# A change to a kernel

A Trainium2 kernel in Tile. Each change is traced through the code before it is run; then its result is given, and at the end why.

## The inputs

From the reference program:

~~~python
D_MODEL = 1024
BATCH = 1
SEQ = 256
DEPTH = 2
N_MIXERS = 2
N_FOX = (DEPTH + 1) // 2
N_HGRN = DEPTH // 2
FOX_HEADS = 16
FOX_HEAD_DIM = D_MODEL // FOX_HEADS
FOX_BLOCK_Q = 128
HGRN_EXPAND = 128
HGRN_HEADS = D_MODEL // HGRN_EXPAND
HGRN_CHUNK = 64
D_FF = ((8 * D_MODEL // 3 + 127) // 128) * 128
N_SUB = 3
EPS = 1e-6
kernel_name = "fox_hgrn2_macaron_adaln_hybrid"
_drawn_inputs = setup_inputs
def setup_inputs(seed: int = 0) -> dict:
    key = jax.random.key(seed)
    ks = jax.random.split(key, 16)
    D, F = D_MODEL, D_FF
    return {
        "x": _normal(ks[0], (BATCH, SEQ, D), 1.0),
        "c": _normal(ks[1], (BATCH, D), 1.0),
        "ada_w": _normal(ks[2], (DEPTH, D, N_SUB * 3 * D), D ** -0.5),
        "ada_b": _normal(ks[3], (DEPTH, N_SUB * 3 * D), 0.02),
        "norm_g": 1.0 + _normal(ks[4], (DEPTH, N_SUB, D), 0.02),
        "ffn_w_up": _normal(ks[5], (DEPTH, 2, D, 2 * F), D ** -0.5),
        "ffn_w_down": _normal(ks[6], (DEPTH, 2, F, D), F ** -0.5),
        "fox_w_in": _normal(ks[7], (N_FOX, D, 4 * D + FOX_HEADS), D ** -0.5),
        "fox_b_f": 2.0 + _normal(ks[8], (N_FOX, FOX_HEADS), 0.5),
        "fox_w_out": _normal(ks[9], (N_FOX, D, D), D ** -0.5),
        "hgrn_w_in": _normal(ks[10], (N_HGRN, D, 4 * D), D ** -0.5),
        "hgrn_norm_g": 1.0 + _normal(ks[11], (N_HGRN, D), 0.02),
        "hgrn_w_out": _normal(ks[12], (N_HGRN, D, D), D ** -0.5),
        "hgrn_lb_logits": _normal(ks[13], (DEPTH, D), 0.5),
        "final_norm_g": 1.0 + _normal(ks[14], (D,), 0.02),
    }
def setup_inputs(seed=0):
    import zlib
    import numpy as np
    out = dict(_drawn_inputs(seed))
    spreads = {}
    factors = {}
    for name, (base, spread) in spreads.items():
        noise = np.random.default_rng([zlib.crc32(name.encode()), seed]).standard_normal(out[name].shape)
        drawn = base * np.exp(spread * noise) if base else spread * noise
        out[name] = __import__('jax').numpy.asarray(drawn.astype(out[name].dtype))
    for name, factor in factors.items():
        out[name] = (out[name] * factor).astype(out[name].dtype)
    return out
~~~

## The kernel

This version passes the check below. Parts that the changes do not touch are left out, as marked.

~~~python
import math
from contextlib import ExitStack
import numpy as np
import concourse.bacc as bacc
import concourse.bass as bass
import concourse.tile as tile
from concourse import mybir
from concourse.bass_utils import run_bass_kernel_spmd
F32 = mybir.dt.float32
F32R = mybir.dt.float32r
BF16 = mybir.dt.bfloat16
I32 = mybir.dt.int32
AF = mybir.ActivationFunctionType
ALU = mybir.AluOpType
AX = mybir.AxisListType
P = 128
S = 256
D = 1024
KC = D // P
FF = 2816
NF = FF // P
NSUB = 3
EPS = 1e-6
FH, FD = 16, 64
HH = 8
LEV = [64, 32, 16, 8, 4, 2, 1]
NEG = -1e30
RAW_BUFS = 7
SPLIT_AHEAD = 2
SUM_LAG = 40
FOLD = (3, 2)
SW_LAG = 20
def shape_constants():
    i = np.arange(P)
    ident = np.eye(P, dtype=np.float32)
    causal = np.where(i[None, :] > i[:, None], np.float32(NEG), np.float32(0)).astype(np.float32)
    lcross = (i[:, None] > i[None, :]).astype(np.float32)
    rcross = (i[:, None] <= i[None, :]).astype(np.float32)
    tl = []
    masks = np.zeros((P, len(LEV), 64), np.int32)
    for li, b in enumerate(LEV):
        T = np.zeros((P, P), np.float32)
        for t in range(P):
            g0 = t // (2 * b) * (2 * b)
            mid = g0 + b
            if t >= mid:
                T[mid:t + 1, t] = 1
            else:
                T[t + 1:mid, t] = 1
        tl.append(T)
        for c in range(64):
            g, r = divmod(c, b)
            masks[g * 2 * b:g * 2 * b + b, li, c] = 1
    sel4 = np.zeros((P, 4), np.float32)
    sel1 = np.zeros((P, 1), np.float32)
    for j in range(4):
        sel4[32 * j, j] = 1
        sel1[32 * j, 0] = 1
    selq = np.zeros((P, 16), np.float32)
    for h in range(16):
        selq[h, h] = -8
        selq[64 + h, h] = -8
    consts = np.concatenate([ident, causal, sel4, selq, sel1], axis=1)
    tmat = np.concatenate([lcross] + tl + [rcross], axis=1)
    return (np.ascontiguousarray(consts), np.ascontiguousarray(tmat),
            np.ascontiguousarray(masks.reshape(P, -1)))
class Trunk:
    def __init__(self, ctx, tc, a, out, subs, final):
        self.tc = tc
        self.nc = tc.nc
        self.a = a
        self.out = out
        self.subs = subs
        self.final = final
        pool = lambda n, b, **k: ctx.enter_context(tc.tile_pool(name=n, bufs=b, **k))
        self.cp = pool("const", 1)
        self.rawp = pool("raw", RAW_BUFS)
        self.wp = pool("wh", SPLIT_AHEAD + 1)
        self.wk = pool("work", 2)
        self.mm = pool("mm", 3, space=bass.MemoryType.PSUM)
        self.aux = pool("aux", 5, space=bass.MemoryType.PSUM)
        self.now = 0
        self.active = []
        self.waiting = []
        self.done = set()
        self.max_active = 2
    def bank(self, name):
        return self.aux.tile([P, 512], F32, tag="aux", name=name)
    def acc(self, name):
        return self.mm.tile([P, 512], F32, tag="mm", name=name)
    def w(self, name):
        return self.wk.tile([P, S], F32, tag="w", name=name, bufs=8)
    def side(self, key, gen, urgent=False):
        self.done.discard(key)
        if urgent:
            self.active.append([self.now, key, gen, True])
        else:
            self.waiting.append((key, gen))
    def advance(self, task):
        try:
            lag = next(task[2])
            task[0] = self.now + lag
        except StopIteration:
            self.active.remove(task)
            self.done.add(task[1])
    def refill(self):
        while self.waiting and sum(not t[3] for t in self.active) < self.max_active:
            key, gen = self.waiting.pop(0)
            self.active.append([self.now, key, gen, False])
    def tick(self, n=1):
        for _ in range(n):
            self.now += 1
            self.pump()
            self.refill()
            for t in list(self.active):
                if t[0] <= self.now:
                    self.advance(t)
    def drain(self, keys):
        while True:
            self.refill()
            left = [t for t in self.active if t[1] in keys]
            if not left:
                pend = [x for x in self.waiting if x[0] in keys]
                if not pend:
                    return
                self.waiting.remove(pend[0])
                self.active.append([self.now, pend[0][0], pend[0][1], False])
                continue
            t = min(self.active, key=lambda t: t[0])
            self.now = max(self.now, t[0])
            self.advance(t)
    def plan(self):
        items = []
        subs = self.subs
        def ada(n, parts):
            l, s = divmod(n, NSUB)
            return [("ada", (l, s, part, k)) for part in parts for k in range(KC)]
        later = []
        for n in subs[1:]:
            later += ada(n, (0, 1, 2))
        quota = {0: 24, 1: 24, 2: 36, 3: 36}
        for pos, n in enumerate(subs):
            l, s = divmod(n, NSUB)
            kind = "ffn" if s != 1 else ("fox" if l == 0 else "hgrn")
            main = []
# ... lines 146 to 168 left out
            if pos == 0:
                items += ada(n, (1, 0))
                extra = ada(n, (2,))
            take = quota.get(n, 0) if len(subs) == 6 else 24
            must = 0
            if pos + 1 < len(subs):
                l1, s1 = divmod(subs[pos + 1], NSUB)
                must = sum(1 for it in later if it[1][:2] == (l1, s1))
            take = max(take, must)
            extra += later[:take]
            later = later[take:]
            ne, nm = len(extra), len(main)
            head = 0 if pos == 0 else 4
            span = max(nm - 8 - head, 1)
            if len(subs) == 1:
                span = 15
            k = 0
            for q, wt in enumerate(main):
                items.append(wt)
                while k < ne and (k + 1) * span <= (q + 1 - head) * ne:
                    items.append(extra[k])
                    k += 1
            items += extra[k:]
        self.items = items
        self.raw_at = (0, 0)
        self.raw_queue = []
        self.n_split = 0
        self.splitting = None
        self.raws = {}
        self.ready = {}
        self.main = [i for i, it in enumerate(items) if it[0] != "ada"]
        self.mpos = -1
        self.ada_acc = None
        self.fold_of = {}
    def wsrc(self, kind, p):
        a = self.a
        r = lambda t: t.rearrange("(k p) f -> p k f", p=P)
        if kind == "ada":
            l, s, part, k = p
            c0 = (s * 3 + part) * D
            return [(None, r(a["ada_w"][l])[:, k:k + 1, c0:c0 + D])], (1, D)
        if kind == "up":
            f, j = p
            w = r(a["ffn_w_up"][f // 2, f % 2])
            return [(slice(0, P), w[:, :, j * P:(j + 1) * P]),
                    (slice(P, 2 * P), w[:, :, FF + j * P:FF + (j + 1) * P])], (KC, 256)
        if kind == "down":
            f, m, n, k0, k1 = p
            w = r(a["ffn_w_down"][f // 2, f % 2])
            return [(None, w[:, k0:k1, m * P:(m + n) * P])], (k1 - k0, n * P)
        base = {"foxq": 0, "foxk": D, "foxv": 2 * D, "foxg": 3 * D, "foxf": 4 * D,
                "hgq": 0, "hgf": D, "hgv": 2 * D, "hgg": 3 * D, "foxo": 0, "hgo": 0}[kind]
        src = {"foxo": "fox_w_out", "hgo": "hgrn_w_out"}.get(kind)
        src = src or ("fox_w_in" if kind[:3] == "fox" else "hgrn_w_in")
        w = r(a[src][0])
        if kind == "foxf":
            return [(None, w[:, :, base:base + FH])], (KC, FH)
        if kind in ("foxv", "hgv"):
            h, kh = p
            return [(None, w[:, kh * 4:kh * 4 + 4, base + h * 512:base + h * 512 + 512])], (4, 512)
        j, = p
        return [(None, w[:, :, base + j * 256:base + (j + 1) * 256])], (KC, 256)
    def emit_raw(self):
        i, half = self.raw_at
        kind, p = self.items[i]
        srcs, (k, c) = self.wsrc(kind, p)
        t = self.rawp.tile([P, 1024], F32, tag="raw", name=f"raw{i}_{half}")
        if len(srcs) == 2:
            v = t.rearrange("p (k c) -> p k c", c=P)
            self.nc.sync.dma_start(v, srcs[half][1])
            last = half == 1
        else:
            n = max(1, 1024 // c)
            k0, k1 = half * n, min(k, half * n + n)
            v = t[:, :(k1 - k0) * c].rearrange("p (k c) -> p k c", c=c)
            self.nc.sync.dma_start(v, srcs[0][1][:, k0:k1, :])
            last = k1 == k
        self.raws.setdefault(i, []).append(v)
        self.raw_queue.append((i, half))
        self.raw_at = (i + 1, 0) if last else (i, half + 1)
    def take_raw(self):
        while len(self.raw_queue) < RAW_BUFS and self.raw_at[0] < len(self.items):
            self.emit_raw()
        i, half = self.raw_queue.pop(0)
        return self.raws[i][half]
    def pieces(self, i):
        kind, p = self.items[i]
        k, c = self.wsrc(kind, p)[1]
        if kind == "up":
            return [(slice(0, KC), slice(0, P)), (slice(0, KC), slice(P, 2 * P))]
        n = max(1, 1024 // c)
        return [(slice(k0, min(k, k0 + n)), slice(0, c)) for k0 in range(0, k, n)]
    def split_gen(self, i):
        nc = self.nc
        kind, p = self.items[i]
        if kind == "ada":
            self.ada_step(p, self.take_raw()[:, 0, :])
            yield
            return
        k, c = self.wsrc(kind, p)[1]
        if kind == "foxf":
            raw = self.take_raw()
            wf = []
            for tag in ("wh", "wl"):
                t = self.wp.tile([P, 2048], F32R, tag=tag, name=f"{tag}{i}")
                nc.gpsimd.memset(t[:, :KC * 80].bitcast(F32), 0.0)
                wf.append(t[:, :KC * 80].rearrange("p (k c) -> p k c", c=80))
            wh, wl = wf
            for o in (0, 64):
                nc.scalar.copy(wh[:, :, o:o + FH], raw)
                nc.vector.tensor_tensor(wl[:, :, o:o + FH], raw, wh[:, :, o:o + FH].bitcast(F32), ALU.subtract)
            self.ready[i] = (kind, wh, wl, None)
            return
        t = self.wp.tile([P, 2048], F32R, tag="wh", name=f"wh{i}")
        wh = t[:, :k * c].rearrange("p (k c) -> p k c", c=c)
        tl = self.wp.tile([P, 2048], F32R, tag="wl", name=f"wl{i}")
        wl = tl[:, :k * c].rearrange("p (k c) -> p k c", c=c)
        fold = i in self.fold_of
        ac = self.wk.tile([P, S], F32, tag="swacc", name="swacc", bufs=1) if fold else None
        for ks, cs in self.pieces(i):
            raw = self.take_raw()
            nc.scalar.copy(wh[:, ks, cs], raw)
            nc.vector.tensor_tensor(wl[:, ks, cs], raw, wh[:, ks, cs].bitcast(F32), ALU.subtract)
            yield
            if fold:
                sh = self.mod(*self.fold_of[i], "shift")
                for q, kk in enumerate(range(ks.start, ks.stop)):
                    if kk == 0:
                        nc.vector.tensor_scalar(ac[:, cs], raw[:, q, :], sh[:, 0:1], None, ALU.mult)
                    else:
                        nc.vector.scalar_tensor_tensor(ac[:, cs], raw[:, q, :], sh[:, kk:kk + 1], ac[:, cs],
                                                       ALU.mult, ALU.add)
                    if q % 3 == 2:
                        yield
        sw = None
        if fold:
            sw = self.wk.tile([P, 2], F32, tag="sw", name="sw", bufs=4)
            self.side(("sw", i), self.sw_task(ac, sw), True)
        self.ready[i] = (kind, wh, wl, (sw, i))
    def sw_task(self, ac, sw):
        nc = self.nc
        yield SW_LAG
        ps = self.bank("swps")
        for cc in range(2):
            nc.tensor.matmul(ps[:, cc:cc + 1], ac[:, cc * P:(cc + 1) * P], self.ones[:, 0:1],
                             start=(cc == 0), stop=True, skip_group_check=True)
        nc.vector.tensor_copy(sw, ps[:, 0:2])
    def split_step(self):
        if self.splitting is None:
            self.splitting = self.split_gen(self.n_split)
        try:
            next(self.splitting)
        except StopIteration:
            self.splitting = None
            self.n_split += 1
    def step_items(self, n):
        goal = self.n_split + n
        while self.n_split < goal:
            self.split_step()
    def pump(self):
        last = self.main[min(self.mpos + SPLIT_AHEAD, len(self.main) - 1)]
        if self.n_split <= last:
            self.split_step()
    def weights(self, kind):
        self.mpos += 1
        i = self.main[self.mpos]
        while self.n_split <= i:
            self.split_step()
        kd, wh, wl, sw = self.ready.pop(i)
        assert kd == kind, (kd, kind)
        return wh, wl, sw
    def ada_step(self, p, raw):
        nc = self.nc
        l, s, part, k = p
        if k == 0:
            self.ada_acc = self.wk.tile([P, D], F32, tag="adaacc", name=f"adaacc{l}{s}{part}", bufs=1)
            nc.vector.tensor_scalar(self.ada_acc, raw, self.cond[:, k:k + 1], None, ALU.mult)
        else:
            nc.vector.scalar_tensor_tensor(self.ada_acc, raw, self.cond[:, k:k + 1], self.ada_acc, ALU.mult, ALU.add)
        if k == KC - 1:
            self.side(("ada", l, s, part), self.ada_finish(l, s, part, self.ada_acc), True)
    def ada_finish(self, l, s, part, total):
        nc = self.nc
        yield SUM_LAG
        ps = self.bank("adaps")
        for c in range(8):
            nc.tensor.matmul(ps[:, c:c + 1], total[:, c * P:(c + 1) * P], self.ones[:, 0:1],
                             start=(c == 0), stop=True, skip_group_check=True)
        mod = self.wk.tile([P, 8], F32, tag=f"mod{part}", name=f"mod{l}{s}{part}", bufs=3)
        nc.vector.tensor_tensor(mod, ps[:, :8], self.adab[:, l * 72 + (s * 3 + part) * 8:][:, :8], ALU.add)
        self.set_mods(l, s, part, mod)
    def mod(self, l, s, what):
        if (l, s, what) not in self.mods:
            self.drain({("ada", l, s, ("shift", "gs", "gate").index(what))})
        return self.mods[(l, s, what)]
    def set_mods(self, l, s, part, mod):
        nc = self.nc
        if part == 0:
            self.mods[(l, s, "shift")] = mod
        elif part == 1:
            gs = self.wk.tile([P, 8], F32, tag="gs", name=f"gs{l}{s}", bufs=3)
            o = (l * 3 + s) * 8
            nc.vector.scalar_tensor_tensor(gs, mod, 1.0, self.vec[:, o:o + 8], ALU.add, ALU.mult)
            self.mods[(l, s, "gs")] = gs
        else:
            if s != 1:
                nc.vector.tensor_scalar(mod, mod, 0.5, None, ALU.mult)
            self.mods[(l, s, "gate")] = mod
    def setup(self):
        nc, cp, a = self.nc, self.cp, self.a
        big = cp.tile([P, 11264], F32, tag="big", name="startbig")
        xt = [big[:, t * D:(t + 1) * D] for t in range(2)]
        abr = big[:72, 2048:2304].rearrange("p (l c) -> p l c", l=2)
        tm = big[:, 2304:3456]
        rows = big[:80, 3456:3584]
        crow = big[:8, 3584:3712]
        self.ident = cp.tile([P, P], F32, name="ident")
        cst = cp.tile([P, 149], F32, name="cst")
        warm = self.w("warm")
        nc.gpsimd.memset(warm[:, 0:1], 0.0)
        nc.scalar.activation(warm[:, 1:2], warm[:, 0:1], AF.Silu)
        nc.sync.dma_start(crow, a["c"].rearrange("b (r p) -> (b r) p", p=P))
        nc.sync.dma_start(self.ident, a["consts"][:, 0:P])
        self.mods = {}
        self.plan()
        r = lambda t: t.rearrange("(r p) -> r p", p=P)
        small = [(rows[0:48, :], a["norm_g"].rearrange("l s (r p) -> (l s r) p", p=P)),
                 (cst, a["consts"][:, P:]),
                 (abr, a["ada_b"].rearrange("l (r p) -> r l p", p=P)),
                 (xt[0], a["x"][0, 0:P, :]),
                 (xt[1], a["x"][0, P:2 * P, :]),
                 (rows[48:56, :], a["hgrn_norm_g"].rearrange("l (r p) -> (l r) p", p=P)),
                 (rows[56:72, :], a["hgrn_lb_logits"].rearrange("l (r p) -> (l r) p", p=P)),
                 (rows[72:80, :], r(a["final_norm_g"]))]
        while len(self.raw_queue) < RAW_BUFS:
            self.emit_raw()
            for dst, src in small[:2]:
                nc.sync.dma_start(dst, src)
            small = small[2:]
        self.ones = cp.tile([P, P], F32, name="ones")
        nc.vector.memset(self.ones, 1.0)
        self.sel4 = cst[:, 128:132]
        self.selq = cst[:, 132:148]
        self.sel1 = cst[:, 148:149]
        self.mhalf = cp.tile([P, 2], F32, name="mhalf")
        nc.gpsimd.memset(self.mhalf, -0.5)
        self.zero = cp.tile([P, S], F32, name="zero")
        nc.gpsimd.memset(self.zero, 0.0)
        self.tm = cp.tile([P, 1152], F32R, name="tm")
        self.identb = cp.tile([P, P], BF16, name="identb")
        self.maskb = cp.tile([P, P], BF16, name="maskb")
        self.hbuf = [cp.tile([P, KC, 512], F32R, name=f"hbuf{i}") for i in range(2)]
        self.bf = cp.tile([P, 1], F32, name="bf")
        self.lmask = cp.tile([P, len(LEV), 64], I32, name="lmask")
        pv = self.bank("pv")
        nc.tensor.transpose(pv[:, :8], crow, self.ident[:8, :8])
        self.cond = cp.tile([P, 8], F32, name="cond")
        nc.scalar.activation(self.cond, pv[:, :8], AF.Silu)
        n_head = self.main[0]
        while self.n_split < 4:
            self.split_step()
        pr = self.bank("pr")
        nc.tensor.transpose(pr[:, :80], rows, self.ident[:80, :80])
        self.vec = cp.tile([P, 80], F32, name="vec")
        nc.vector.tensor_copy(self.vec, pr[:, :80])
        pa = self.bank("pa")
        for l in range(2):
            nc.tensor.transpose(pa[:, l * 72:(l + 1) * 72], abr[:, l, :], self.ident[:72, :72])
        self.adab = cp.tile([P, 144], F32, name="adab")
        nc.vector.tensor_copy(self.adab, pa[:, :144])
        self.x = cp.tile([P, KC, S], F32, name="x")
        self.sq = None
        self.fold = None
        self.closing = False
        for k in range(KC):
            px = self.bank("px")
            for t in range(2):
                nc.tensor.transpose(px[:, t * P:(t + 1) * P], xt[t][:, k * P:(k + 1) * P], self.ident)
            nc.scalar.copy(self.x[:, k, :], px[:, :S])
            self.x_ready(k)
            if k % 2 == 1:
                self.step_items(1)
        l, s = divmod(self.subs[0], NSUB)
        self.step_items(1)
        r = self.rstd()
        self.step_items(2)
        self.rb = self.spread(r)
        self.step_items(1)
        gs = self.mod(l, s, "gs")
        us = []
        for k in range(KC):
            us.append(self.w("u"))
            nc.vector.scalar_tensor_tensor(us[k], self.x[:, k, :], gs[:, k:k + 1], self.rb, ALU.mult, ALU.mult)
            if k % 2 == 1 and self.n_split < n_head:
                self.step_items(1)
        while self.n_split < n_head:
            self.split_step()
        self.mod(l, s, "shift")
        self.split_step()
        for k in range(KC):
# ... lines 469 to 482 left out
    def lb_setup(self):
        nc, cp = self.nc, self.cp
        lg = self.vec[:, 56:72].rearrange("p (l k) -> p l k", k=8)
        mx = cp.tile([P, 8], F32, name="lbmx")
        nc.vector.tensor_tensor(mx, lg[:, 0], lg[:, 1], ALU.max)
        e = cp.tile([P, 2, 8], F32, name="lbe")
# ... lines 489 to 491 left out
        sm = cp.tile([P, 8], F32, name="lbsm")
        nc.vector.tensor_tensor(sm, e[:, 0], e[:, 1], ALU.add)
        nc.vector.reciprocal(sm, sm)
        self.lb = cp.tile([P, 8], F32, name="lb")
        for l in range(2):
            nc.vector.tensor_tensor(e[:, l], e[:, l], sm, ALU.mult)
        nc.vector.tensor_tensor(self.lb, e[:, 0], e[:, 1], ALU.add)
        nc.vector.tensor_tensor(self.lb, self.lb, e[:, 0], ALU.subtract)
        self.oml = cp.tile([P, 8], F32, name="oml")
        nc.vector.tensor_scalar(self.oml, self.lb, -1.0, 1.0, ALU.mult, ALU.add)
        self.ghalf = cp.tile([P, 8], F32, name="ghalf")
        nc.vector.tensor_scalar(self.ghalf, self.vec[:, 48:56], 0.5, None, ALU.mult)
    def x_ready(self, k):
        nc = self.nc
        if self.fold:
            gs = self.mod(*self.fold, "gs")[:, k:k + 1]
            u = self.ubuf[:, k, :]
            nc.scalar.activation(u[:, :S], self.x[:, k, :], AF.Copy, scale=gs)
# ... lines 510 to 513 left out
        if k == 0:
            self.sq = self.wk.tile([P, S], F32, tag="sqacc", name="sqacc", bufs=1)
# ... lines 516 to 519 left out
        if k < KC - 1:
            nc.vector.tensor_tensor(self.sq, self.sq, t, ALU.add)
        else:
            self.sq_last = t
    def rstd(self):
        nc = self.nc
        ps = self.bank("nps")
        for i, sq in enumerate((self.sq, self.sq_last)):
            for t in range(2):
                nc.tensor.matmul(ps[:, t:t + 1], sq[:, t * P:(t + 1) * P], self.ones[:, 0:1],
                                 start=(i == 0 and t == 0), stop=(i == 1), skip_group_check=True)
        r = self.wk.tile([P, 2], F32, tag="rstd", name="rstd")
        nc.vector.tensor_scalar(r, ps[:, 0:2], 1.0 / D, EPS, ALU.mult, ALU.add)
        self.last_pow = nc.gpsimd.tensor_tensor(r, r, self.mhalf, ALU.pow).ins
        return r
    def spread(self, r):
        nc = self.nc
        rp = self.bank("rb")
        for t in range(2):
            dg = self.wk.tile([P, P], F32, tag="diag", name="diag")
            nc.vector.tensor_scalar(dg, self.ident, r[:, t:t + 1], None, ALU.mult)
            nc.tensor.matmul(rp[:, t * P:(t + 1) * P], self.ones, dg, start=(t == 0), stop=True, skip_group_check=True)
        rb = self.wk.tile([P, S], F32, tag="rbs", name="rbs", bufs=1)
        nc.scalar.copy(rb, rp[:, :S])
        return rb
    def h_chunk(self, k, l, s, dst):
        nc = self.nc
        gs = self.mod(l, s, "gs")
        u = self.w("u")
        nc.vector.scalar_tensor_tensor(u, self.x[:, k, :], gs[:, k:k + 1], self.rb, ALU.mult, ALU.mult)
        self.h_shift(u, k, l, s, dst)
    def h_shift(self, u, k, l, s, dst):
        nc = self.nc
        sh = self.mod(l, s, "shift")
        a = nc.scalar.activation(dst[:, k, :S], u, AF.Identity, bias=sh[:, k:k + 1])
        v = nc.vector.scalar_tensor_tensor(dst[:, k, S:], u, sh[:, k:k + 1], dst[:, k, :S].bitcast(F32),
                                           ALU.add, ALU.subtract)
        self.last_shift = (a.ins, v.ins)
    def norm_task(self, l, s, dst):
        yield 5
        with self.tc.high_priority():
            r = self.rstd()
        yield 6
        with self.tc.high_priority():
            self.rb = self.spread(r)
            for k in range(KC):
                self.h_chunk(k, l, s, dst)
    def mm3(self, ps, wh, wl, hx, first, last):
        nc = self.nc
        nc.tensor.matmul(ps, wh, hx[:, :S], start=first, stop=False, skip_group_check=True)
        nc.tensor.matmul(ps, wh, hx[:, S:], start=False, stop=False, skip_group_check=True)
        nc.tensor.matmul(ps, wl, hx[:, :S], start=False, stop=last, skip_group_check=True)
        self.tick()
    def group(self, kinds, src, need=None):
        ws = [self.weights(kd) for kd in kinds]
        pss = [self.acc("pf") for _ in kinds]
        for k in range(KC):
            if need:
                need(k)
            for (wh, wl, _), ps in zip(ws, pss):
                for c in range(2):
                    self.mm3(ps[:, c * S:(c + 1) * S], wh[:, k, c * P:(c + 1) * P], wl[:, k, c * P:(c + 1) * P],
                             src[:, k, :], k == 0 and c == 0, k == KC - 1)
        return pss, [w[2] for w in ws]
    def first_group(self, kinds):
        if not self.fold:
            return [self.block(kd, self.h) for kd in kinds]
        self.side("norm", self.norm_task(*self.fold, self.h), True)
        pss, sws = self.group(kinds, self.ubuf)
        self.drain({"norm"})
        return [self.unfold(self.halves(ps), sw) for ps, sw in zip(pss, sws)]
    def unfold(self, ps, sw):
        self.drain({("sw", sw[1])})
        t = [self.w("fold") for _ in range(2)]
        for c in range(2):
            self.nc.vector.tensor_tensor(t[c], self.rb, ps[c], ALU.mult)
        return t, sw[0]
    def block(self, kind, src):
        wh, wl, sw = self.weights(kind)
        if sw[0] is not None:
            src = self.ubuf
        ps = self.acc("pf")
# ... lines 602 to 609 left out
    def halves(self, ps):
        return [ps[:, 0:S], ps[:, S:2 * S]]
    def split_act(self, dst, v):
        nc = self.nc
        nc.scalar.copy(dst[:, :S], v)
        nc.vector.tensor_tensor(dst[:, S:], v, dst[:, :S].bitcast(F32), ALU.subtract)
    def x_update(self, ps, m, gate):
        nc = self.nc
        with self.tc.high_priority():
            nc.vector.scalar_tensor_tensor(self.x[:, m, :], ps, gate[:, m:m + 1], self.x[:, m, :], ALU.mult, ALU.add)
            self.x_ready(m)
    def open_next(self, n):
        i = self.subs.index(n)
        if i + 1 < len(self.subs):
            nxt = self.subs[i + 1]
            self.fold = divmod(nxt, NSUB)
            for j in self.first_items[nxt]:
                self.fold_of[j] = self.fold
        else:
            self.fold = None
            self.open_close()
    def out_proj(self, kind, n, need):
        l, s = divmod(n, NSUB)
        self.ubuf, ox = self.h, self.ubuf
        self.h = ox
        gate = self.mod(l, s, "gate")
        pss, _ = self.group([kind] * 2, ox, need)
        for b in range(4):
            ps = self.halves(pss[b]) if b < 2 else self.block(kind, ox)[0]
            for c in range(2):
                self.x_update(ps[c], 2 * b + c, gate)
    def ffn(self, n):
        nc = self.nc
        l, s = divmod(n, NSUB)
        gx = self.cp.tile([P, NF, 512], F32R, tag="big", name=f"gx{l}{s}")
        def use(j, ps, sw=None):
            sa = self.w("sa")
            g = self.w("g")
            if sw is None:
                nc.scalar.activation(sa, ps[0], AF.Silu)
                nc.vector.tensor_tensor(g, sa, ps[1], ALU.mult)
            else:
                nc.scalar.activation(sa, ps[0], AF.Silu, bias=sw[:, 0:1])
                nc.vector.scalar_tensor_tensor(g, ps[1], sw[:, 1:2], sa, ALU.add, ALU.mult)
            self.split_act(gx[:, j, :], g)
        for j, (ps, sw) in enumerate(self.first_group(["up"] * 2)):
# ... lines 656 to 658 left out
        self.open_next(n)
        gate = self.mod(l, s, "gate")
        m = 0
        while m < KC:
# ... lines 663 to 665 left out
            while k < NF:
                wh, wl, _ = self.weights("down")
                for i in range(wh.shape[1]):
                    for c in range(w):
                        self.mm3(ps[:, c * S:(c + 1) * S], wh[:, i, c * P:(c + 1) * P], wl[:, i, c * P:(c + 1) * P],
                                 gx[:, k, :], k == 0 and c == 0, k == NF - 1)
                    k += 1
            for c in range(w):
# ... lines 674 to 696 left out
    def fox(self, n):
        nc, wk = self.nc, self.wk
        big = self.cp.tile([P, 11264], F32, tag="big", name="foxbig")
        v = big[:, 0:2048].rearrange("p (t c) -> p t c", t=2)
# ... lines 701 to 706 left out
        def apply(j, o):
            og = self.w("og")
            nc.vector.scalar_tensor_tensor(og, sg[:, j, :], 1.0, o, ALU.add, ALU.mult)
            self.split_act(ox[:, j, :], og)
        def use_g(b, ps, sw=None):
            for c in range(2):
                j = 2 * b + c
                if sw is None:
                    nc.scalar.activation(sg[:, j, :], ps[c], AF.Tanh, scale=0.5)
                else:
                    hb = wk.tile([P, 1], F32, tag="hb", name="hb", bufs=4)
                    nc.vector.tensor_scalar(hb, sw[:, c:c + 1], 0.5, None, ALU.mult)
                    nc.scalar.activation(sg[:, j, :], ps[c], AF.Tanh, scale=0.5, bias=hb)
                have_g.add(j)
                if j in have_o:
                    apply(j, so[:, j, :])
        for b, (ps, sw) in enumerate(self.first_group(["foxg"] * 2)):
# ... lines 724 to 726 left out
        ps = self.acc("pz")
        M = 80
        for k in range(KC):
            self.mm3(ps[:M, :S], wfh[:, k, :], wfl[:, k, :], self.h[:, k, :], k == 0, k == KC - 1)
        z = self.w("z")
        nc.vector.tensor_scalar(z[:M], ps[:M, :S], self.bf[:M, :], None, ALU.add)
        na = self.w("na")
        nc.vector.scalar_tensor_tensor(na[:M], z[:M], -1.0, z[:M], ALU.mult, ALU.min)
        nc.scalar.activation(na[:M], na[:M], AF.Exp)
        nc.scalar.activation(na[:M], na[:M], AF.Ln, bias=self.ones[:M, 0:1])
        nc.vector.scalar_tensor_tensor(z[:M], z[:M], 0.0, na[:M], ALU.min, ALU.subtract)
        cum = wk.tile([P, S], F32, tag="cum", name="cum", bufs=1)
        nc.vector.tensor_tensor_scan(cum[:M], z[:M], self.zero[:M], 0.0, ALU.add, ALU.add)
        for i in range(2):
            for t in qk[i]:
# ... lines 742 to 748 left out
        for j in range(4):
# ... lines 750 to 758 left out
            for h in range(4):
                lo = 64 if h % 2 == 0 else 0
                sel = self.selq[lo:lo + FH, 4 * j + h:4 * j + h + 1]
                nc.vector.tensor_scalar(q[lo:lo + FH, h, :], self.zero[lo:lo + FH, :], sel, None, ALU.add)
            for c in range(2):
                self.side(2 * j + c, self.fox_pair(2 * j + c, q[:, 2 * c:2 * c + 2, :], k[:, 2 * c:2 * c + 2, :],
# ... lines 765 to 769 left out
    def fox_pair(self, j, q, k, v, so, apply, have_g, have_o):
        nc, wk = self.nc, self.wk
        sm = wk.tile([P, 2, 2], F32, tag="sm", name="sm", bufs=3)
        nm = wk.tile([P, 2, 2], F32, tag="nm", name="nm", bufs=3)
        pp = []
        for e in range(2):
            ps = self.bank("sc")
            nc.tensor.matmul(ps[:, P:384], q[:, e, P:], k[:, e, :], start=True, stop=False, skip_group_check=True)
            nc.tensor.matmul(ps[:, 0:P], q[:, e, :P], k[:, e, :P], start=False, stop=False, skip_group_check=True)
            nc.tensor.matmul(ps[:, 256:384], self.identb, self.maskb, start=False, stop=False,
                             skip_group_check=True)
            nc.tensor.matmul(ps[:, 0:P], self.identb, self.maskb, start=False, stop=True, skip_group_check=True)
            nc.vector.tensor_reduce(nm[:, 0, e:e + 1], ps[:, 0:P], AX.X, ALU.max, negate=True)
            nc.vector.tensor_reduce(nm[:, 1, e:e + 1], ps[:, P:384], AX.X, ALU.max, negate=True)
            nc.vector.tensor_scalar(nm[:, :, e], nm[:, :, e], 0.125, None, ALU.mult)
            p = wk.tile([P, 512], F32, tag="mx", name="p", bufs=6)[:, :384]
# ... lines 786 to 789 left out
            pp.append(p)
        yield 12
        nc.vector.tensor_scalar(sm, sm, 2.0, None, ALU.mult)
        nc.vector.reciprocal(sm, sm)
        pts = []
        for e in range(2):
# ... lines 796 to 798 left out
            t = wk.tile([P, 512], F32, tag="mx", name="pts", bufs=6)[:, :384]
# ... lines 800 to 803 left out
            pts.append(t)
        yield 5
        po = self.bank("po")
        for t in range(2):
            for e in range(2):
                o = po[:, t * P + e * FD:t * P + (e + 1) * FD]
                hc = slice((2 * j + e) * FD, (2 * j + e + 1) * FD)
                if t == 0:
                    nc.tensor.matmul(o, pts[e][:, 0:P], v[:, 0, hc], start=(e == 0), stop=True, skip_group_check=True)
                else:
                    nc.tensor.matmul(o, pts[e][:, P:2 * P], v[:, 0, hc], start=False, stop=False,
                                     skip_group_check=True)
                    nc.tensor.matmul(o, pts[e][:, 2 * P:], v[:, 1, hc], start=False, stop=True, skip_group_check=True)
        on = self.w("on")
        for t in range(2):
            for e in range(2):
                c = slice(t * P + e * FD, t * P + (e + 1) * FD)
                nc.vector.tensor_scalar(on[:, c], po[:, c], sm[:, t, e:e + 1], None, ALU.mult)
        yield 4
        pr = self.bank("pr")
        for t in range(2):
# ... lines 825 to 827 left out
        else:
            nc.scalar.copy(so[:, j, :], pr[:, :S])
        have_o.add(j)
    def hgrn(self, n):
        nc, wk = self.nc, self.wk
        if not hasattr(self, "lb"):
            self.lb_setup()
        big = self.cp.tile([P, 11264], F32, tag="big", name="hgbig")
# ... lines 836 to 841 left out
        self.hE.append(wk.tile([P, D], F32, tag="wide", name="E3", bufs=1).rearrange("p (l c) -> p l c", c=P))
        ox = self.ubuf
        def use_f(b, ps, sw=None):
            for c in range(2):
# ... lines 846 to 850 left out
                else:
                    nb = wk.tile([P, 1], F32, tag="hb", name="hb", bufs=4)
# ... lines 853 to 855 left out
                nc.vector.tensor_scalar(f[:, h, :], f[:, h, :], self.oml[:, h:h + 1], self.lb[:, h:h + 1],
                                        ALU.mult, ALU.add)
                nc.vector.tensor_scalar(kk[:, h, :], kk[:, h, :], self.oml[:, h:h + 1], None, ALU.mult)
        for b, (ps, sw) in enumerate(self.first_group(["hgf"] * 2)):
# ... lines 860 to 864 left out
        def use_q(b, ps):
            for c in range(2):
                h = 2 * b + c
                nc.scalar.copy(q[:, h, :], ps[c])
                self.side(h, self.hgrn_head(h, q, kk, f, v))
        def use_g(b, ps):
            for c in range(2):
                h = 2 * b + c
                self.drain({h})
                pc = ps[c]
                t = self.w("gt")
                nc.scalar.activation(t, pc, AF.Tanh, scale=0.5)
                nc.vector.scalar_tensor_tensor(t, t, 1.0, pc, ALU.add, ALU.mult)
                o = self.w("ho")
                nc.vector.scalar_tensor_tensor(o, t, self.ghalf[:, h:h + 1], q[:, h, :], ALU.mult, ALU.mult)
                self.split_act(ox[:, h, :], o)
# ... lines 881 to 891 left out
    def hgrn_head(self, h, qs, kk, lf, v):
        nc, wk = self.nc, self.wk
        q, k = qs[:, h, :], kk[:, h, :]
        pt = self.bank("plf")
        for t in range(2):
            nc.tensor.transpose(pt[:, t * P:(t + 1) * P], lf[:, h, t * P:(t + 1) * P], self.ident)
        lt = wk.tile([P, 512], F32R, tag="mx", name="lt", bufs=6).rearrange("p (j s) -> p j s", j=2)
        nc.scalar.copy(lt[:, 0], pt[:, :S])
        nc.vector.tensor_tensor(lt[:, 1], pt[:, :S], lt[:, 0].bitcast(F32), ALU.subtract)
        yield 4
        E = [self.hE[(2 * h + t) % 4] for t in range(2)]
        lo = (1, 0)
        for t in range(2):
            for i in range(2):
# ... lines 906 to 910 left out
                nc.scalar.activation(E[t].rearrange("p l c -> p (l c)")[:, i * 512:(i + 1) * 512], pd, AF.Exp)
            yield 3
            if t == 0:
                nc.vector.tensor_tensor(E[0][:, 0, :], E[0][:, 0, :], k[:, :P], ALU.mult)
            else:
                nc.vector.tensor_tensor(E[1][:, 7, :], E[1][:, 7, :], q[:, P:], ALU.mult)
            for li, b in enumerate(LEV):
                x = E[t][:, li + lo[t], :].rearrange("p (g u b) -> p g u b", u=2, b=b)
                for u, src in ((0, k), (1, q)):
                    y = src[:, t * P:(t + 1) * P].rearrange("p (g u b) -> p g u b", u=2, b=b)
                    nc.vector.tensor_tensor(x[:, :, u, :], x[:, :, u, :], y[:, :, u, :], ALU.mult)
        yield 6
        at = wk.tile([P, 512], F32, tag="mx", name="at", bufs=6)
        ats = [at[:, :S], at[:, S:S + P]]
        pc = self.bank("pc")
        for t in range(2):
            nc.tensor.matmul(pc[:, t * P:(t + 1) * P], k[:, t * P:(t + 1) * P], q[:, t * P:(t + 1) * P],
                             start=(t == 0), stop=True, skip_group_check=True)
        nc.tensor.matmul(pc[:, S:S + P], E[0][:, 0, :], E[1][:, 7, :], start=False, stop=True, skip_group_check=True)
        for t in range(2):
            nc.vector.tensor_tensor(ats[t][:, :P], self.ident, pc[:, t * P:(t + 1) * P], ALU.mult)
        nc.scalar.copy(ats[0][:, P:], pc[:, S:S + P])
        for t in range(2):
            pa = self.bank("pA")
            for li, b in enumerate(LEV):
                x = E[t][:, li + lo[t], :]
                xr = x.rearrange("p (g u b) -> p g u b", u=2, b=b)[:, :, 1, :]
                nc.tensor.matmul(pa[:, li * 64:(li + 1) * 64], x, xr, start=(li == 0), stop=True, skip_group_check=True)
            for li, b in enumerate(LEV):
                o = ats[t][:, :P].rearrange("p (g u b) -> p g u b", u=2, b=b)[:, :, 1, :]
                nc.vector.copy_predicated(o, self.lmask[:, li, :].rearrange("p (g b) -> p g b", b=b),
                                          pa[:, li * 64:(li + 1) * 64].rearrange("p (g b) -> p g b", b=b))
        yield 8
        while not self.v_ready:
            yield 4
        po = self.bank("pho")
        hc = slice(h * P, (h + 1) * P)
        nc.tensor.matmul(po[:, :P], ats[0][:, :P], v[:, 0, hc], start=True, stop=True, skip_group_check=True)
        nc.tensor.matmul(po[:, P:S], ats[0][:, P:], v[:, 0, hc], start=False, stop=False, skip_group_check=True)
        nc.tensor.matmul(po[:, P:S], ats[1], v[:, 1, hc], start=False, stop=True, skip_group_check=True)
        on = self.w("hon")
        ms = wk.tile([P, 2], F32, tag="hms", name="hms")
        for t in range(2):
            nc.scalar.activation(on[:, t * P:(t + 1) * P], po[:, t * P:(t + 1) * P], AF.Square,
                                 accum_out=ms[:, t:t + 1])
        nc.vector.tensor_scalar(ms, ms, 1.0 / P, EPS, ALU.mult, ALU.add)
        nc.gpsimd.tensor_tensor(ms, ms, self.mhalf, ALU.pow)
        for t in range(2):
            nc.vector.tensor_scalar(on[:, t * P:(t + 1) * P], po[:, t * P:(t + 1) * P], ms[:, t:t + 1], None, ALU.mult)
        yield 10
        pr = self.bank("hpr")
        for t in range(2):
            nc.tensor.transpose(pr[:, t * P:(t + 1) * P], on[:, t * P:(t + 1) * P], self.ident)
        nc.scalar.copy(q, pr[:, :S])
    def open_close(self):
        self.closing = True
        self.y = [self.wk.tile([P, D], F32, tag=t, name=f"y_{t}", bufs=1) for t in ("adaacc", "wide")]
    def y_task(self, k):
        nc = self.nc
        u = self.x[:, k, :]
        if self.final:
            u = self.w("uf")
            nc.scalar.activation(u, self.x[:, k, :], AF.Copy, scale=self.vec[:, 72 + k:73 + k])
        yield 6
        ps = self.bank("fin")
        for t in range(2):
            nc.tensor.transpose(ps[:, t * P:(t + 1) * P], u[:, t * P:(t + 1) * P], self.ident)
        for t in range(2):
            nc.scalar.copy(self.y[t][:, k * P:(k + 1) * P], ps[:, t * P:(t + 1) * P])
# ... lines 980 to 992 left out
    def run(self):
# ... lines 994 to 996 left out
        i = 0
        for n in self.subs:
            l, s = divmod(n, NSUB)
            size = {1: (21 if l == 0 else 20)}.get(s, NF + 13)
            self.first_items[n] = self.main[i:i + FOLD[s == 1]]
            i += size
        assert i == len(self.main), (i, len(self.main))
        for n in self.subs:
            l, s = divmod(n, NSUB)
            if s != 1:
                self.ffn(n)
# ... lines 1008 to 1012 left out
_INS = ["x", "c", "ada_w", "ada_b", "norm_g", "ffn_w_up", "ffn_w_down", "fox_w_in", "fox_b_f", "fox_w_out",
        "hgrn_w_in", "hgrn_norm_g", "hgrn_w_out", "hgrn_lb_logits", "final_norm_g"]
def build(inputs, subs=(0, 1, 2, 3, 4, 5), final=True):
    nc = bacc.Bacc("TRN2", target_bir_lowering=False, num_devices=1)
    arrays, args = {}, {}
    consts, tmat, lmask = shape_constants()
    every = {n: np.ascontiguousarray(inputs[n]) for n in _INS}
    every.update(consts=consts, tmat=tmat, lmask=lmask)
    for name, arr in every.items():
        arrays[f"in_{name}_dram"] = arr
        args[name] = nc.dram_tensor(f"in_{name}_dram", arr.shape, mybir.dt.from_np(arr.dtype),
                                    kind="ExternalInput").ap()
    out = nc.dram_tensor("out_0_dram", (1, S, D), F32, kind="ExternalOutput").ap()
    with tile.TileContext(nc) as tc:
        with ExitStack() as ctx:
            Trunk(ctx, tc, args, out, list(subs), final).run()
    return nc, arrays
def kernel(**inputs):
    nc, arrays = build(inputs)
    r = run_bass_kernel_spmd(nc, [arrays], core_ids=[0])
    return r.results[0]["out_0_dram"]
~~~

## The check

Each version is built for the chip and then run in the instruction-level simulator with its race detector on. The run must end, and the outputs must be finite and agree with the reference within bounds. A version can fail by a data race, a semaphore race, a deadlock, NaN or inf, wrong values, a read of memory that it has not written, or a refusal by the build. The simulator fills memory that was never written with NaN and refuses most reads of bytes that still belong to an earlier tile. Tile gives a tile its slot at its first write; tiles of one tag take their slots in the order in which the code first writes them, while other ready work may be reordered; a deadlock over slots is found when the kernel is built.

## Change 1, to the kernel above

~~~diff
--- before.py
+++ after.py
@@ -29,7 +29,7 @@
 SPLIT_AHEAD = 2
 SUM_LAG = 40
 FOLD = (3, 2)
-SW_LAG = 20
+SW_LAG = 60
 def shape_constants():
     i = np.arange(P)
     ident = np.eye(P, dtype=np.float32)
@@ -284,7 +284,7 @@
         tl = self.wp.tile([P, 2048], F32R, tag="wl", name=f"wl{i}")
         wl = tl[:, :k * c].rearrange("p (k c) -> p k c", c=c)
         fold = i in self.fold_of
-        ac = self.wk.tile([P, S], F32, tag="swacc", name="swacc", bufs=1) if fold else None
+        ac = self.wk.tile([P, S], F32, tag="swacc", name="swacc", bufs=3) if fold else None
         for ks, cs in self.pieces(i):
             raw = self.take_raw()
             nc.scalar.copy(wh[:, ks, cs], raw)
@@ -341,7 +341,8 @@
         nc = self.nc
         l, s, part, k = p
         if k == 0:
-            self.ada_acc = self.wk.tile([P, D], F32, tag="adaacc", name=f"adaacc{l}{s}{part}", bufs=1)
+            tag = "wide" if l * NSUB + s == self.subs[0] and part == 0 else "adaacc"
+            self.ada_acc = self.wk.tile([P, D], F32, tag=tag, name=f"adaacc{l}{s}{part}", bufs=1)
             nc.vector.tensor_scalar(self.ada_acc, raw, self.cond[:, k:k + 1], None, ALU.mult)
         else:
             nc.vector.scalar_tensor_tensor(self.ada_acc, raw, self.cond[:, k:k + 1], self.ada_acc, ALU.mult, ALU.add)
@@ -351,11 +352,16 @@
         nc = self.nc
         yield SUM_LAG
         ps = self.bank("adaps")
-        for c in range(8):
-            nc.tensor.matmul(ps[:, c:c + 1], total[:, c * P:(c + 1) * P], self.ones[:, 0:1],
-                             start=(c == 0), stop=True, skip_group_check=True)
+        quarters = total.rearrange("p (c j w) -> p j c w", j=4, w=32)
+        for j in range(4):
+            nc.tensor.matmul(ps[32 * j:32 * j + 32, :S], self.ones[:, :32], quarters[:, j],
+                             start=True, stop=True, skip_group_check=True)
+        yield 4
+        tr = self.w("adatr")
+        nc.vector.transpose(tr, ps[:, :S])
         mod = self.wk.tile([P, 8], F32, tag=f"mod{part}", name=f"mod{l}{s}{part}", bufs=3)
-        nc.vector.tensor_tensor(mod, ps[:, :8], self.adab[:, l * 72 + (s * 3 + part) * 8:][:, :8], ALU.add)
+        nc.vector.tensor_tensor(mod, tr.rearrange("p (c i) -> p c i", i=32)[:, :, 0],
+                                self.adab[:, l * 72 + (s * 3 + part) * 8:][:, :8], ALU.add)
         self.set_mods(l, s, part, mod)
     def mod(self, l, s, what):
         if (l, s, what) not in self.mods:
~~~

### Trace

1. The diff, hunk by hunk.
 - `SW_LAG = 60`: the delay in ticks before `sw_task` is emitted; it touches the reads of `ac` and one aux bank.
 - `bufs=3` on tag `swacc`: [128, 256] fp32, 1 KiB per partition per slot, so 2 KiB more.
 - `ada_step`: the accumulator of the first sub's part 0 goes to tag `wide` (4 KiB, one slot), shared with `E3` and `y_wide`.
 - `ada_finish`: eight one-column matmuls become four 256-column matmuls into partitions 32j..32j+31 of one aux bank. A `yield 4` follows, then a VectorE transpose into a new tile `adatr` of tag `w` (eight slots), and the bias add reads `adatr` instead of PSUM.

2. `SW_LAG` and `swacc`. Could the longer lag leave `ac` unread when its slot is wanted? `FOLD = (3, 2)` gives at most three folded items per sub, and `bufs=3` gives three slots, so three accumulators can wait together. `unfold` calls `self.drain({("sw", sw[1])})`, which emits the task whatever its lag, and `drain` moves `self.now` forward. `sw` itself has `bufs=4`. The tail of `block` is left out. On the printed lines the lag only moves instructions later, and `self.drain({("sw", sw[1])})` closes it. The growth of 2 KiB is small and the SBUF total cannot be formed from the printed lines.

3. Tag `wide`. Is its one slot held by another user when part 0 of the first sub writes it? `E3` is allocated in `hgrn` (sub 4) and `y_wide` in `open_close`, after the last sub. The first sub's part 0 is items 8..15 in `setup`, and its last reader is the matmul group in `ada_finish`. Part 1 (items 0..7) uses `adaacc`, and part 2 comes later in `adaacc`, so the two head accumulators no longer contend. The printed later users come long after the release.

4. The arithmetic of the new sum. `total` is [128, 1024]; `"p (c j w) -> p j c w"` with j=4, w=32 gives c=8. `quarters[:, j]` is [128, 8, 32], 256 columns with element (c, w) at c*128 + 32j + w. The stationary `self.ones[:, :32]` has K=128, M=32, so every row of `ps[32j:32j+32, :S]` holds S(c*128+32j+w) in column c*32+w. For j=0, c=0, w=5 this is column 5; for j=2, c=3, w=7 it is 3*128+71=455; for j=3, c=7, w=31 it is 1023.
 The VectorE transpose works on independent 32×32 blocks, as the Trainium skill states in its comparison of the transpose paths. Block (j, c) then gives `tr[32j+w, c*32+i]` = `ps[32j+i, c*32+w]`. Taking i=0 yields `mod[p, c]` = S(c*128+p), the same as the old `ps[:, c:c + 1]`. The values match.

5. PSUM rules for the four matmuls. Does `start=True` on each clear an earlier one's result? The Trainium skill's PSUM page confines the cleared bits to the bank times the 32-partition quadrants written, and each matmul writes one different quadrant; no data is cleared either. All four use the full 128 rows, so they differ in column tile only, and starts 0, 32, 64, 96 are legal column tiles. 256 fp32 columns are 1 KiB, within a bank. The transpose reads one PSUM input and writes SBUF fp32, and all of `ps[:, :256]` was written. Nothing is wrong here.

6. The slot of `adatr`. `w()` is tag `w` with `bufs=8`. Who holds those slots when `adatr` is first written? In `setup`:
 `us.append(self.w("u"))` runs for k = 0..7 and writes eight tiles of tag `w`. The list is kept for the loop `for k in range(KC):` after `self.mod(l, s, "shift")`. That loop's body is left out; what can be said is that `us[k]` is kept in a list past the first loop, and `h_shift(self, u, k, l, s, dst)` is the printed step that consumes such a `u`, with `bias=sh[:, k:k + 1]`.

7. Is part 0's `ada_finish` emitted before or after the `us`? Count `n_split`. `plan` puts `ada(n, (1, 0))` first: part 1 is items 0..7, part 0 is items 8..15, so `n_head = self.main[0]` is 16.
 - `while self.n_split < 4` gives 4.
 - The x loop steps one item at k = 1, 3, 5, 7: 8. Item 7 registers the part 1 task.
 - `step_items(1)`, `step_items(2)`, `step_items(1)`: 9, 11, 12.
 - `self.mod(l, s, "gs")` drains part 1. Its `adatr` is emitted here, before any `u`, and is released by the bias add. This first trip is harmless.
 - The `us` loop steps one item at k = 1, 3, 5, 7: 13, 14, 15, 16. Item 15, the one with `k == KC - 1` for part 0, is processed after `us[7]` has been written.
 So the part 0 task first exists after all eight `u` writes. It runs in `self.mod(l, s, "shift")` through `drain`: the four matmuls, `yield 4`, then `tr = self.w("adatr")` and the transpose, the ninth `w` tile in that run.

8. Can a slot become free for it? Tiles of one tag get slots in the order of their first writes, so `adatr` comes after `us[7]` and cannot overtake. Eight slots hold `us[0]`..`us[7]`. `us[0]` is released only after its last reader, the shift step, whose bias `sh` is `self.mods[(l, s, "shift")]`, the tile `mod`. `mod` is written by the add that reads `tr`. So `adatr` waits for the release of `us[0]`, that release waits for `h_shift`, `h_shift` waits for `mod`, and `mod` waits for `adatr`. The cycle closes.
 Before the change `ada_finish` took no `w` tile: the add read `ps[:, :8]` directly, so eight slots sufficed.

9. Does the hidden loop offer an escape? Only if at least one `us` tile has no read that needs the shift. The last printed read before the drain is none at all: between `us` and `self.mod(l, s, "shift")` only `split_step` calls stand, and items 12..15 touch `raw`, `cond` and the accumulator. Any read in the later loop that needs the shift keeps the slot, and `h` cannot be formed without the shift. An independent copy of `u` there is not excluded, but nothing printed suggests one.

10. The remaining places. Later `ada_finish` calls take a `w` slot among short-lived tiles such as `sa`, `g` and `og`, each consumed at once. These look safe and come later in any case.

11. Weighing. The sum is computed correctly, and the PSUM and tag `wide` changes hold up. The deciding fault is the ninth `w` tile in `setup`, which does not depend on timing and is met at the start of the kernel when slots are assigned. The forecast is a deadlock over slots, found when the kernel is built.

Verdict before the run: it deadlocks (chance of passing: 4 in 100).

### Result

The version deadlocked.

~~~text
DeadlockException: Deadlock detected!
Tile adatr_281 (needed by I-282, InstStreamTranspose from kernel.py::361) is waiting for a slot of tag 'w' of pool 'work' (bufs=8); all of that tag's slots are held by u_248, u_250, u_255, u_257, u_262, u_264, u_269, u_271.
Tile wh22_410 (needed by I-414, InstTensorCopy from kernel.py::290) is waiting for a slot of tag 'wh' of pool 'wh' (bufs=3); all of that tag's slots are held by wh16_285, wh18_335, wh20_363.
Tile raw29_1_543 (needed by I-544, InstDMACopy from kernel.py::238) is waiting for a slot of tag 'raw' of pool 'raw' (bufs=7); all of that tag's slots are held by raw22_0_337, raw22_1_344, raw24_0_365, raw24_1_372, raw26_0_412, raw26_1_419, raw29_0_493.
If the tiles on a line above must be live at the same time, raise bufs= for their tag or give some of them another tag.
  line 1037, in kernel: nc, arrays = build(inputs)
  line 1032, in build: with tile.TileContext(nc) as tc:
~~~

## Why change 1 failed

Another version passed the same check. Against the failing version:

~~~diff
--- before.py
+++ after.py
@@ -357,7 +357,7 @@
             nc.tensor.matmul(ps[32 * j:32 * j + 32, :S], self.ones[:, :32], quarters[:, j],
                              start=True, stop=True, skip_group_check=True)
         yield 4
-        tr = self.w("adatr")
+        tr = self.wk.tile([P, S], F32, tag="adatr", name="adatr", bufs=1)
         nc.vector.transpose(tr, ps[:, :S])
         mod = self.wk.tile([P, 8], F32, tag=f"mod{part}", name=f"mod{l}{s}{part}", bufs=3)
         nc.vector.tensor_tensor(mod, tr.rearrange("p (c i) -> p c i", i=32)[:, :, 0],
~~~

The rule comes from the message: a tile waits when all slots of its tag are held. It lists `adatr_281` needing a slot of tag `w` (bufs=8) with eight `u` tiles holding them.

In `setup`, `us.append(self.w("u"))` runs eight times and fills the tag. The item whose `k == KC - 1` registers part 0's `ada_finish` is stepped only after `us[7]` is written, so that task is emitted by `self.mod(l, s, "shift")`. There `tr = self.w("adatr")` asks for a ninth slot.

The `u` tiles are kept for the shift loop, whose body is left out; it likely reads `sh` as `h_shift` does. That shift is `mod`, computed from `tr`. So `tr` waits for a `u` to be released, and each `u` waits for `mod`. The old code read `ps[:, :8]` straight from PSUM and took no `w` tile, so eight slots were enough.

The blocked `wh22_410` and `raw29_1_543` are likely downstream: weights stay held until matmuls that need the shifted input.

The repair line gives `adatr` its own tag with one slot, [128, 256] fp32, 1 KiB per partition. That removes the wait on the `u` tiles, so it cures the cycle. One slot serves, since each `tr` is released by the bias add that reads it.

On a chip. The build stops while the instructions are being ordered, so no program exists and nothing reaches a chip.

The trace in hindsight. No step that the forecast rests on proved false. Step 3 is wrong in one detail: `open_close` is reached through `self.open_next(n)` inside the last sub's `ffn`, not after the last sub; that is still long after the head accumulator's last read, so its conclusion stands. Step 7 decided it: the recount 4, 8, 9, 11, 12, 13 to 16 holds, with items 0..7 for part 1 and 8..15 for part 0, so part 0's `adatr` follows `us[7]`. The message names eight `u` holders and confirms it. Steps 8 and 9 rest on the left-out loop body to say that `us` is still read after the shift; the message settles that the slots stayed held. Steps 2, 3 and 4 (lag, tag `wide`, block transpose) closed without a run of this version, but the passing version keeps those lines. No second fault was named. Step 10's view of later `ada_finish` calls on tag `w` is not run, as the passing version gives them another tag.

To carry over. When a change makes a helper take a tile from a shared tag, find every place that emits the helper and count the tiles of that tag already written and still to be read there; if their last reads need the helper's result, the slots must exceed that count.
